# A change to a kernel

A Trainium2 kernel in raw Bass. Each change is traced through the code before it is run; then its result is given, and at the end why.

## The inputs

From the reference program:

~~~python
D_MODEL = 1024
BATCH = 1
SEQ = 512
DEPTH = 1
MEM_LEN = 256
MIX_WIDTH = D_MODEL
HGRN_WIDTH = MIX_WIDTH // 2
MLSTM_WIDTH = MIX_WIDTH - HGRN_WIDTH
HGRN_HEADS = 4
HGRN_HEAD_DIM = HGRN_WIDTH // HGRN_HEADS
MLSTM_HEADS = 4
MLSTM_HEAD_DIM = MLSTM_WIDTH // MLSTM_HEADS
CONV_WIDTH = 5
XATTN_HEADS = 4
XATTN_HEAD_DIM = D_MODEL // XATTN_HEADS
D_FF = 4 * D_MODEL
CHUNK = 64
NORM_EPS = 1e-6
MLSTM_FGATE_BIAS = 3.0
IN_SPLITS = (HGRN_WIDTH, HGRN_WIDTH, HGRN_WIDTH, HGRN_WIDTH, HGRN_WIDTH,
             MLSTM_WIDTH, MLSTM_WIDTH, MLSTM_WIDTH, MLSTM_WIDTH,
             MLSTM_HEADS, MLSTM_HEADS, MLSTM_HEADS, MLSTM_HEADS)
D_IN = 5 * HGRN_WIDTH + 4 * MLSTM_WIDTH + 4 * MLSTM_HEADS
ATT_HEADS = 8
ATT_KV_HEADS = 2
ATT_HEAD_DIM = 64
ATT_GROUP = ATT_HEADS // ATT_KV_HEADS
ATT_Q_DIM = ATT_HEADS * ATT_HEAD_DIM
ATT_KV_DIM = ATT_KV_HEADS * ATT_HEAD_DIM
WINDOW = 128
ATT_BLOCK = 128
ROPE_DIM = ATT_HEAD_DIM // 4
ROPE_THETA = 500000.0
GLA_HEADS = 4
EPS = 1e-6
def setup_inputs(seed=0):
    out = dict(first_inputs(seed))
    for name, value in second_inputs(seed + 1).items():
        if name != "x":
            out[name + "_2"] = value
    return out
def setup_inputs(seed=0):
    import zlib
    import numpy as np
    out = dict(_drawn_inputs(seed))
    spreads = {}
    factors = {'norm_xattn': 7.923,
     'norm_mem': 4.104,
     'mlstm_conv_b': 5.558,
     'attn_sink_2': 57.519,
     'norm_ple_2': 3.007}
    for name, (base, spread) in spreads.items():
        noise = np.random.default_rng([zlib.crc32(name.encode()), seed]).standard_normal(out[name].shape)
        drawn = base * np.exp(spread * noise) if base else spread * noise
        out[name] = __import__('jax').numpy.asarray(drawn.astype(out[name].dtype))
    for name, factor in factors.items():
        out[name] = (out[name] * factor).astype(out[name].dtype)
    return out
~~~

## The kernel

This version passes the check below. Parts that the changes do not touch are left out, as marked.

~~~python
from contextlib import ExitStack
from itertools import chain
import numpy as np
import concourse.bass as bass
from concourse import mybir
ALU = mybir.AluOpType
ACT = mybir.ActivationFunctionType
F32 = mybir.dt.float32
F32R = mybir.dt.float32r
I32 = mybir.dt.int32
AX = mybir.AxisListType
P = 128
S = 512
D = 1024
ST = S // P
KT = D // P
# ... lines 17 to 19 left out
C = 128
# ... lines 21 to 23 left out
NE = 16
CAP = 2 * S // NE
PAIRS = NE // 2
RING = 16
XPANEL = 2048
PANEL = 4096
ARENA = 26960
# ... lines 31 to 34 left out
LEFT, RIGHT = (0, 1, 2, 3), (4, 5, 6, 7)
STAGES = [("norm_mix", KT), ("proj_h", 20), ("gz", 1), ("hgrn", HG_OPS, LEFT), ("proj_m", 16, RIGHT),
          ("conv0", 4, LEFT), ("norm_mem", KT, LEFT), ("conv1", 4, LEFT), ("xk0", 4, RIGHT), ("gates", 1, (4,)),
          ("xk1", 4, (5, 6, 7, 4)), ("xv", 4, RIGHT), ("spread", 2 * H, (0, 1)), ("mlstm", H * 2 * ST, (2, 3)),
          ("turn_a", 4, RIGHT), ("turn_b", 4, RIGHT), ("out1", 8),
          ("norm_x", KT), ("xqkv", 8), ("xscore", 16), ("xturn", 8),
          ("xpv", 8), ("xout", 8), ("norm_mlp", KT), ("up0", 16), ("down0", 8), ("up1", 16), ("down1", 8),
# ... lines 42 to 50 stand in the diff
           (("mix_g", "hgrn_norm", 0, 4), ("mix_g2", "mlstm_norm", 0, 4), ("gla_g", "gla_norm_2", 0, 8),
            ("bias_f", "gla_gate_bias_fwd_2", 0, 4), ("bias_b", "gla_gate_bias_bwd_2", 0, 4)))
BASE, BANK, USE = {}, [], []
_uses = [0] * 8
for _name, _count, *_where in STAGES:
    BASE[_name] = len(BANK)
# ... lines 57 to 65 left out
def build(nc, ctx, A, out):
    def sb(name, shape, dt=F32):
        return ctx.enter_context(nc.sbuf_tensor(name, shape, dt))
    x_keep = nc.dram_tensor("x_keep", (S, D), F32, kind="Internal").ap()
    p_keep = nc.dram_tensor("p_keep", (P, 8 * 512), F32, kind="Internal").ap()
    def sem(name):
        return ctx.enter_context(nc.semaphore(name))
    arena_at = -(-nc.sbuf_base // 32) * 32
    arena = sb("arena", [P, ARENA])
    arena_r = nc.alloc_sbuf_tensor_at("arena_r", [P, ARENA], F32R, offset=arena_at)
    X = sb("X", [P, ST, D])
    shared_at = -(-nc.sbuf_base // 32) * 32
# ... lines 78 to 84 stand in the diff
    levels_m = sb("levels_m", [P, 2, len(LEVELS), 64])
    tri = sb("tri", [P, 3, P])
    band = sb("band", [P, 3, P])
    iota = sb("iota", [P, CAP])
    PT = sb("PT", [P, 2, P])
# ... lines 90 to 92 left out
    small = sb("small", [P, 256])
    banks = [ctx.enter_context(nc.psum_tensor(f"bank{i}", [P, S], F32)) for i in range(8)]
    class Area:
        def __init__(self, at=0, of=None):
            self.at, self.of = at, arena if of is None else of
        def take(self, *dims):
            n = int(np.prod(dims))
            a = self.of[:, self.at:self.at + n]
            self.at += n
            assert self.at <= ARENA, self.at
            if len(dims) == 1:
                return a
            names = "abcdef"[:len(dims)]
            return a.rearrange(f"p ({' '.join(names)}) -> p {' '.join(names)}", **dict(zip(names, dims)))
# ... lines 107 to 111 left out
    def S_(name):
        if name not in sems:
            sems[name] = sem(name)
        return sems[name]
    def bank_claim(pe, n):
        if USE[n]:
            pe.wait_ge(bank_free[BANK[n]], USE[n])
        return banks[BANK[n]]
    def bank_ready(ins, n):
        ins.then_inc(bank_full[BANK[n]], 1)
    def bank_written(eng, n):
        eng.wait_ge(bank_full[BANK[n]], USE[n] + 1)
    def bank_take(eng, n):
        bank_written(eng, n)
        return banks[BANK[n]]
    def bank_release(ins, n):
        ins.then_inc(bank_free[BANK[n]], 1)
    def bank_done(eng, n):
        eng.wait_ge(bank_free[BANK[n]], USE[n] + 1)
    def release_own(eng, ins, n):
        bank_release(ins, n)
        bank_done(eng, n)
# ... lines 134 to 142 left out
    PB = {}
    own_signals = split_count = 0
    part_used = sem("part_used")
    def add(w, c0, n, base, groups=4, k0=0, kt=KT, closes=True, split=True):
# ... lines 147 to 150 left out
        for q in range(count):
            last = closes and q == count - 1
            src = w[0, (k0 + q * kp) * P:(k0 + (q + 1) * kp) * P, c0:c0 + n].rearrange("(k p) n -> p k n", p=P)
# ... lines 154 to 160 left out
    def stage(name, w, cols, base=None, **kw):
        PB[name] = len(panels)
# ... lines 163 to 176 left out
    for half in range(2):
# ... lines 178 to 215 left out
        for name, _, _, count in COLUMNS[which]:
# ... lines 217 to 219 left out
    def par(name, i):
        which, c = COL[name]
        return PT[:, which, c + i:c + i + 1]
# ... lines 223 to 232 left out
    MIX = a.take(ST, D)
# ... lines 234 to 254 left out
    CIN = X.rearrange("p j (a s) -> p (j a) s", s=S)
# ... lines 256 to 274 left out
    XS = MIX
    mean8 = small[:, 224:240].rearrange("p (w i j) -> p w i j", w=2, i=2)
    var = small[:, 240:248].rearrange("p (w j) -> p w j", w=2)
    inv = small[:, 248:256].rearrange("p (w j) -> p w j", w=2)
    eps_ = small[:, 17:18]
    def first_act(act):
        act.wait_ge(S_("consts"), 1)
        act.activation(small[:, 19:20], eps_, ACT.Sqrt)
        for j in range(ST + 1):
            if j < ST:
                act.wait_ge(S_("x_in%d" % j), 16)
                act.activation(XS[:, j, :], X[:, j, :], ACT.Square, scale=1.0 / 32.0, accum_out=mean8[:, 0, 0, j:j + 1]).then_inc(S_("first_sq"), 1)
            if j:
                act.wait_ge(S_("first_sq"), j)
                act.activation(var[:, 0, j - 1:j], mean8[:, 0, 0, j - 1:j], ACT.Sqrt, bias=eps_).then_inc(S_("first_sd"), 1)
# ... lines 290 to 292 left out
    def first_dve(dve, link):
        for j in range(ST):
            dve.wait_ge(S_("first_sd"), j + 1)
            link(dve.reciprocal(inv[:, 0, j:j + 1], var[:, 0, j:j + 1]))
            dve.tensor_scalar(XS[:, j, :], X[:, j, :], inv[:, 0, j:j + 1], None, ALU.mult).then_inc(S_("first_xs"), 1)
# ... lines 298 to 300 left out
    def first_pe(pe):
        pe.wait_ge(S_("ident"), 1)
        for j in range(ST):
            pe.wait_ge(S_("first_xs"), j + 1)
            for d in range(KT):
                bank = bank_claim(pe, BASE["norm_mix"] + d)
# ... lines 307 to 361 stand in the diff
                bank_done(act, added[i * ST + j])
                last = act.activation(half(XS, j, i), half(X, j, i), ACT.Square, scale=1.0 / 32.0, accum_out=mean8[:, 0, i, j:j + 1])
            if i:
                last.then_inc(S_("late_sq"), 1)
            for d in range(4 * i, 4 * i + 4):
                evac_hi(act, base + d, XTS[:, 0, d, :], par(gain, d))
    def late_root(act, k):
        act.wait_ge(S_("late_ms"), k)
        act.activation(var[:, 0], var[:, 0], ACT.Sqrt, bias=eps_).then_inc(S_("late_sd"), 1)
# ... lines 371 to 378 left out
    def late_sum(dve, link, k):
        dve.wait_ge(S_("late_sq"), k)
        return dve.tensor_tensor(var[:, 0], mean8[:, 0, 0], mean8[:, 0, 1], ALU.add)
# ... lines 382 to 389 left out
    def add_scaled(dve, n, j, i):
        bank = bank_take(dve, n)
        return dve.scalar_tensor_tensor(half(X, j, i), bank[:, :], inv[:, 0, j:j + 1], half(X, j, i), ALU.mult, ALU.add)
    def keep_busy(pe, n, count):
        bank = bank_claim(pe, n)
        for _ in range(count):
            pe.matmul(bank[:, :], ident[:, :], ones[:, :], start=True, stop=True)
    def fused_pe(pe, tag, base, spare):
# ... lines 398 to 405 stand in the diff
            bank_ready(ins, base + d)
    def final_mix_act(act, added):
        act.activation(small[:, 19:20], eps_, ACT.Sqrt)
        for i in range(2):
            for j in range(ST):
                bank_done(act, added + i * ST + j)
                act.activation(SQX[:, j, :], half(X, j, i), ACT.Square, scale=1.0 / 32.0, accum_out=mean8[:, 0, i, j:j + 1])
                act.wait_ge(S_("xg"), i * ST + j + 1)
                last = act.activation(SQG[:, j, :], half(XS, j, i), ACT.Square, scale=1.0 / 32.0, accum_out=mean8[:, 1, i, j:j + 1])
            last.then_inc(S_("final_sq"), 1)
            act.wait_ge(S_("final_sq"), i + 1)
        act.wait_ge(S_("fused_ms"), fth("n5"))
        act.activation(var, var, ACT.Sqrt).then_inc(S_("fused_sd"), 1)
        act.wait_ge(S_("fused_r"), fth("n5"))
        for i in range(2):
            act.activation(half(XS, ST - 1, i), half(XS, ST - 1, i), ACT.Copy, scale=inv[:, 1, ST - 1:ST]).then_inc(S_("fused_xa"), 1)
        for d in range(KT):
            evac_hi(act, BASE["norm_mix2"] + d, XTS[:, 0, d, :], par("norm_mix_2", d))
    def final_mix_dve(dve, link, added):
        dve.wait_ge(S_("nf_in"), 16)
        for i in range(2):
            for j in range(ST):
                n = added + i * ST + j
                release_own(dve, add_scaled(dve, n, j, i), n)
                dve.tensor_tensor(half(XS, j, i), half(X, j, i), bc[:, i * 512:(i + 1) * 512], ALU.mult).then_inc(S_("xg"), 1)
# ... lines 431 to 433 left out
        dve.scalar_tensor_tensor(var[:, 1], var[:, 0], EPS, var[:, 1], ALU.mult, ALU.add).then_inc(S_("fused_ms"), 1)
        dve.wait_ge(S_("fused_sd"), fth("n5"))
        dve.reciprocal(inv, var).then_inc(S_("fused_r"), 1)
        dve.wait_ge(S_("fused_r"), fth("n5"))
        for i in range(2):
            for j in range(ST - 1):
                last = dve.tensor_scalar(half(XS, j, i), half(XS, j, i), inv[:, 1, j:j + 1], None, ALU.mult)
# ... lines 441 to 443 left out
        for j in range(ST):
            last = dve.scalar_tensor_tensor(X[:, j, :], X[:, j, :], inv[:, 0, j:j + 1], bc[:, 0:D], ALU.mult, ALU.mult)
# ... lines 446 to 455 left out
    def product(pe, w, x, fm, toks=S, cn=512, ready=None):
        for _ in product_steps(pe, w, x, fm, toks, cn, ready):
            pass
    def product_steps(pe, w, x, fm, toks=S, cn=512, ready=None):
        panel = panels[w]
        for p in panel["parts"]:
            part = parts[p]
            if part["split"]:
                pe.wait_ge(S_("w_split"), part["split"])
                halves = [h.rearrange("p (k n) -> p k n", k=part["kp"]) for h in split_slot(p)]
                pairs = ((0, 0), (0, 1), (1, 0))
            else:
                pe.wait_ge(raw_full[p % 4], 16 * (p // 4 + 1))
                halves = [raw(p).rearrange("p (k n) -> p k n", k=part["kp"])]
                pairs = ((0, 0),)
            for kk in range(part["kp"] if ready is not None else 0):
                if isinstance(ready, Hidden):
                    pe.wait_ge(S_("ht_lo"), ready.first + part["k0"] + kk + 1)
                else:
                    bank_done(pe, ready[part["k0"] + kk])
            for g in range(panel["groups"]):
                n = panel["base"] + g
                opens = p == panel["parts"][0] and not (w > 0 and not panels[w - 1]["closes"])
                bank = bank_claim(pe, n) if opens else banks[BANK[n]]
                for kk in range(part["kp"]):
                    k = part["k0"] + kk
                    for a, b in pairs:
                        if fm:
                            W_, x_ = halves[a][:, kk, g * P:(g + 1) * P], x[b][:, k, 0:toks]
                            dst = bank[:, 0:toks]
                        else:
                            j, c0 = g % ST, g // ST * 512
                            x_, W_ = halves[a][:, kk, c0:c0 + cn], x[b][:, k, j * P:(j + 1) * P]
                            dst = bank[:, 0:cn]
                        first = opens and kk == 0 and (a, b) == (0, 0)
                        final = part["bank"] is not None and kk == part["kp"] - 1 and (a, b) == pairs[-1]
                        ins = pe.matmul(dst, W_, x_, start=first, stop=final)
                if part["bank"] is not None:
                    bank_ready(ins, n)
                elif g == panel["groups"] - 1:
                    ins.then_inc(part_used, 1)
                yield
    both_of = lambda t, *at: [t[:, b][at] if at else t[:, b] for b in range(2)]
    XB = [XTS[:, b] for b in range(2)]
    split_turn = [0]
    def split_parts_of(pool, link, name, count=None, skip=0, takes_over=False):
# ... lines 502 to 538 left out
    def run_steps(steps, count):
        for _ in range(count):
            next(steps, None)
# ... lines 542 to 548 left out
    def evac_hi(act, n, dst, gain=1.0, toks=S):
        bank = bank_take(act, n)
        act.activation(dst, bank[:, 0:toks], ACT.Copy, scale=gain).then_inc(S_("x_hi"), 1)
        turned["act"] += 1
    def evac_lo(dve, n, dst, hi, gain=1.0, toks=S):
        turned["dve"] += 1
        dve.wait_ge(S_("x_hi"), turned["dve"])
        bank_release(dve.scalar_tensor_tensor(dst, banks[BANK[n]][:, 0:toks], gain, hi.bitcast(F32), ALU.mult, ALU.subtract), n)
    def add_dve(dve, added):
        for i in range(2):
            for j in range(ST):
                n = added[i * ST + j]
                bank = bank_take(dve, n)
                xs = X[:, j, i * 512:(i + 1) * 512]
                bank_release(dve.tensor_tensor(xs, bank[:, :], xs, ALU.add), n)
    hg_order = [("own", 0, 0)]
    for m in range(2 * ST + 1):
        last = m % ST == ST - 1
# ... lines 567 to 820 left out
        for _ in steps:
# ... lines 822 to 827 left out
        bank = bank_claim(pe, n)
# ... lines 829 to 833 left out
        steps = chain(*(product_steps(pe, PB["xv"] + i, MEMTS, fm=False) for i in range(2)))
# ... lines 835 to 869 left out
        steps = product_steps(pe, PB["out1"], XB, fm=False, ready=turned)
# ... lines 871 to 875 left out
        for _ in steps:
# ... lines 877 to 951 left out
        bank = bank_take(act, n)
        for i, dst in enumerate((ATM, ETM)):
# ... lines 954 to 1124 left out
    SQG = a.take(ST, 512)
# ... lines 1126 to 1143 left out
    PRO = a.take(3, ST, 384)
    a = Area(sco_at)
    AQ = a.take(ST, 8, 64)
    KDUP = a.take(ST, 2, 2, 64)
# ... lines 1148 to 1159 left out
    GR = [bc[:, :].rearrange("p (j x) -> p j x", j=ST), Area(ST * D).take(ST, 512)]
    SGG = X.rearrange("p j (a s) -> p (j a) s", s=S)
    GTS = Area(ST * D + 2 * H * S, arena_r).take(2, KT, S)
    a = Area(ST * D)
    AFF = a.take(ST, NE)
    SLOT = a.take(ST, NE)
# ... lines 1166 to 1169 left out
    AOH = a.take(S)
    oht_at = a.at
    a.take(2, S)
    hidt_at = a.at
# ... lines 1174 to 1179 stand in the diff
    AFS = [small[:, 20 + i:21 + i] for i in range(2)]
    b = Area(xg_at)
    AFT = b.take(S)
    WRK = b.take(S)
# ... lines 1184 to 1190 stand in the diff
    ring = inner[0:6] + outer[4:8] + outer[2:4] + outer[0:2] + inner[6:8]
    assert len(ring) == RING
    out2 = [BASE["out2a"] + j for j in range(4)] + [BASE["out2b"] + j for j in range(4)]
    ple = [BASE["ple_a"] + j for j in range(3)] + [BASE["ple_b"] + j for j in range(2)] + [BASE["ple_c"] + j for j in range(3)]
# ... lines 1195 to 1199 left out
    SQF = arena[:, ring_at + 2 * XPANEL:ring_at + 4 * XPANEL].rearrange("p (i j d) -> p i j d", i=2, j=ST)
# ... lines 1201 to 1236 left out
    def attn_pe(pe, steps):
        at = rope_steps
        for op, (what, h, x) in enumerate(att_order):
# ... lines 1240 to 1252 left out
            else:
                for i in range(3):
                    bank_done(pe, att_bank["turn", h, i])
                for i, (n, kb) in enumerate(att_pairs):
                    first = i == 0 or att_pairs[i - 1][0] != n
                    last = i == len(att_pairs) - 1 or att_pairs[i + 1][0] != n
# ... lines 1259 to 1290 left out
    def attn_dve(dve, link):
        dve.memset(SCO[:, :, 0, 0:P], NEG)
        link(dve.memset(SCO[:, :, ST - 1, 2 * P:3 * P], NEG))
        for h in range(NH + 3):
# ... lines 1295 to 1312 left out
            if 1 <= h <= NH:
# ... lines 1314 to 1317 left out
                for n in range(ST):
                    last = dve.tensor_scalar(PRO[:, v % 3, n, :], PRO[:, v % 3, n, :], att_cell(head_r, v)[:, n:n + 1], None, ALU.mult)
# ... lines 1320 to 1335 left out
    def gla_pe(pe, steps):
        run_steps(steps, gla_first)
        for k, (what, m, x) in enumerate(gla_order):
# ... lines 1339 to 1348 left out
            elif what == "out":
# ... lines 1350 to 1353 left out
                for h in range(2 * x, 2 * x + 2):
                    dst = bank[:, (h % 2) * 256:(h % 2 + 1) * 256]
# ... lines 1356 to 1367 left out
    def gla_evacuate(act, done, steps_done):
        while done[0] < 12 and 16 * (done[0] // 4) + 12 + done[0] % 4 < steps_done:
# ... lines 1370 to 1372 left out
            dst = SGG[:, i, :] if i < 8 else GR[0][:, i - 8, :]
# ... lines 1374 to 1437 left out
    def gla_dve(dve, link):
        for m in range(2 * ST + 1):
# ... lines 1440 to 1471 left out
            for h in range(H):
                n = gla_bank["state", m - 1, h // 2]
                bank = bank_take(dve, n)
                src = bank[:, (h % 2) * 256:(h % 2 + 1) * 256]
# ... lines 1476 to 1486 left out
        for half in range(2):
            dve.wait_ge(S_("gr"), half + 1)
            for c in range(ST):
                for h in range(2 * half, 2 * half + 2):
                    o = GO[:, c, h * 256:(h + 1) * 256]
                    last = dve.scalar_tensor_tensor(o, o, head_r[:, 4 * c + h:4 * c + h + 1], GR[half][:, c, (h % 2) * 256:(h % 2 + 1) * 256], ALU.mult, ALU.mult)
# ... lines 1493 to 1495 left out
    def gla_turn(pe, half):
        pe.wait_ge(S_("gla_o"), half + 1)
# ... lines 1498 to 1518 left out
    x_bank = {x: BASE["experts"] + n for n, x in enumerate(x_order)}
# ... lines 1520 to 1524 left out
    def expert_load(sp, q):
        e, c, w, i = q % 2, q // 2 % 4, q // 8 % 3, q // 24
        src = A[("w_exp_gate_2", "w_exp_up_2", "w_exp_down_2")[w]][0, 2 * i + e].rearrange("(p c r) n -> c p (r n)", c=4, r=2)[c]
        if q >= RING:
            sp.wait_ge(S_("x_used"), (q - RING) // 2 + 1)
        sp.dma_start(ring[q % RING], src).then_inc(panels_full[q // 2 % (RING // 2)], 16)
# ... lines 1531 to 1538 stand in the diff
                k = 2 * c + kk
                for h in range(2):
                    for e in range(2):
                        stay = HIDT[:, k, x_rows(e)] if name == "y" else XG[:, k, x_rows(e)]
                        panel = ring[x_panel(i, w, c, e) % RING].rearrange("p (k n) -> p k n", k=2)
# ... lines 1544 to 1548 left out
            else:
                ins.then_inc(bank_full[BANK[x_bank[name, i, 1]]], 1)
# ... lines 1551 to 1561 left out
    def expert_gather(pe, i, half):
        if i == PAIRS:
            return
        pe.wait_ge(S_("oh"), i + 1)
        n = x_bank["x", i, half]
        bank = bank_claim(pe, n)
        for dd in range(4):
            d = 4 * half + dd
            for j in range(ST):
                ins = pe.matmul(bank[:, dd * P:(dd + 1) * P], XS[:, j, d * P:(d + 1) * P], OH[:, j].rearrange("p e c -> p (e c)"),
                                start=j == 0, stop=j == ST - 1)
        bank_ready(ins, n)
        if half == 0:
            return
        n = x_bank["o", i, 0]
        bank = bank_claim(pe, n)
        pe.wait_ge(S_("aoh"), i + 1)
        for j in range(ST):
# ... lines 1580 to 1586 stand in the diff
            expert_scatter(pe, i - 1)
        expert_product(pe, "u", 1, i)
        expert_gather(pe, i + 1, 0)
        pe.wait_ge(S_("hid"), 2 * i + 2)
        for h in range(2):
            n = x_bank["t", i, h]
# ... lines 1593 to 1599 left out
    def expert_act(act, i):
        for h in range(2):
            n = x_bank["g", i, h]
            bank = bank_take(act, n)
            act.activation(eights(HG, h), in_order(bank[:, :]), ACT.Silu).then_inc(S_("silu"), 1)
            act.wait_ge(S_("silu"), 2 * i + h + 1)
            act.sem_inc(bank_free[BANK[n]], 1)
# ... lines 1607 to 1611 left out
        for h in range(2):
            n = x_bank["y", i, h]
            bank = bank_take(act, n)
            act.activation(YPS[0][:, h * 512:(h + 1) * 512], bank[:, :], ACT.Copy, scale=AFS[i % 2]).then_inc(S_("yp_hi"), 1)
    def expert_choice(dve, i):
# ... lines 1617 to 1619 left out
        dve.tensor_tensor(OH, iota[:, :].unsqueeze(1).unsqueeze(1).to_broadcast(cells),
                          SLOT[:, :, 2 * i:2 * i + 2].unsqueeze(3).to_broadcast(cells), ALU.is_equal).then_inc(S_("oh"), 1)
# ... lines 1622 to 1624 left out
    def expert_gathered(dve, i):
# ... lines 1626 to 1628 left out
        for half in range(2):
            n = x_bank["x", i, half]
            bank = bank_take(dve, n)
            gain = PT[:, which, c0 + 4 * half:c0 + 4 * half + 4].unsqueeze(2).to_broadcast([P, 4, P])
            bank_release(dve.tensor_tensor(XG[:, 4 * half:4 * half + 4, :], bank[:, :].rearrange("p (d c) -> p d c", d=4), gain, ALU.mult), n)
        n = x_bank["o", i, 0]
        bank = bank_take(dve, n)
# ... lines 1636 to 1655 left out
    def ple_product(pe, g):
        bank = bank_claim(pe, ple[g])
        for k in range(2):
            ins = pe.matmul(bank[:, :], PTT[:, k, g % ST * P:(g % ST + 1) * P], WP[:, k, g // ST * 512:g // ST * 512 + 512], start=k == 0, stop=k == 1)
        bank_ready(ins, ple[g])
    def ple_evacuate(act, g):
        bank = bank_take(act, ple[g])
        bank_release(act.activation(PS_[g], bank[:, :], ACT.Copy), ple[g])
    @block.gpsimd
    def _(pool):
        link = Chain(pool, "pool_own")
# ... lines 1667 to 1737 left out
    def _(pe):
# ... lines 1739 to 1743 left out
        steps = chain(*(product_steps(pe, PB["proj_m"] + i, XB, fm=i < 2) for i in range(4)))
        hg_pe(pe, steps)
        mix_pe(pe, steps)
        steps = product_steps(pe, PB["out1"] + 1, XB, fm=False)
        run_steps(steps, 8)
        late_pe(pe, eight("out1"), BASE["norm_x"], 0)
        for _ in steps:
            pass
        steps = product_steps(pe, PB["xqkv"], XB, fm=True, ready=eight("norm_x"))
        run_steps(steps, 4)
        late_pe(pe, eight("out1"), BASE["norm_x"], 1)
        for _ in steps:
# ... lines 1756 to 1777 left out
        steps = product_steps(pe, PB["xout"] + 1, XB, fm=False)
        run_steps(steps, 8)
        late_pe(pe, eight("xout"), BASE["norm_mlp"], 0)
        for _ in steps:
            pass
        for half_ in range(2):
# ... lines 1784 to 1799 left out
        steps = chain(*(product_steps(pe, PB["proj_g"] + i, XB, fm=i < 2) for i in range(4)))
        run_steps(steps, rope_steps)
        pe.wait_ge(S_("roped"), 1)
        for i in range(6):
            n = BASE["turn_qk"] + i
            bank = bank_claim(pe, n)
            for j in range(ST):
                src = (AQ[:, j, 2 * i:2 * i + 2, :].rearrange("p h x -> p (h x)") if i < 4
# ... lines 1808 to 1814 left out
        steps = chain(*(product_steps(pe, PB["gatt"] + i, XB, fm=True) for i in range(2)))
# ... lines 1816 to 1821 left out
        for _ in steps:
# ... lines 1823 to 1825 left out
        steps = chain(*(product_steps(pe, PB["proj_r"] + i, XB, fm=i < 2) for i in range(4)))
# ... lines 1827 to 1829 left out
        for _ in steps:
            pass
        steps = product_steps(pe, PB["ygla"], [GTS[:, b] for b in range(2)], fm=True, ready=eight("turn_gla"))
        run_steps(steps, 6)
        gla_turn(pe, 1)
        for _ in steps:
            pass
        product(pe, PB["ygla"] + 1, [GTS[:, b] for b in range(2)], fm=True)
        product(pe, PB["out2"], XB, fm=False, ready=eight("ygla"))
        pe.wait_ge(S_("p_in"), 16)
        for k in range(2):
            n = BASE["turn_p"] + k
            bank = bank_claim(pe, n)
# ... lines 1843 to 1862 stand in the diff
        bank = bank_claim(pe, n)
# ... lines 1864 to 1886 stand in the diff
            expert_pe(pe, i)
        bank_done(pe, x_bank["o", PAIRS - 1, 0])
        expert_scatter(pe, PAIRS - 1)
        late_pe(pe, last_scatter, BASE["norm_ple"], 0)
        steps = product_steps(pe, PB["ple_gate"], XB, fm=False, ready=eight("norm_ple"))
        run_steps(steps, 4)
        late_pe(pe, last_scatter, BASE["norm_ple"], 1)
        for _ in steps:
# ... lines 1895 to 1897 left out
    def _(act):
        link = Chain(act, "act_own")
# ... lines 1900 to 1904 left out
        act.activation(CS_, ANG[:, 0], ACT.Sin, scale=0.5).then_inc(S_("sin"), 1)
# ... lines 1906 to 1909 left out
        for d in range(2):
# ... lines 1911 to 1919 left out
            act.activation(t, t, ACT.Ln, bias=1.0).then_inc(S_("ln_h"), 1)
# ... lines 1921 to 1962 left out
        for half_ in range(2):
# ... lines 1964 to 1974 left out
        bank = bank_take(act, BASE["z"])
# ... lines 1976 to 1983 left out
        act.activation(OTS[:, 0], OT, ACT.Copy).then_inc(S_("ot_hi"), 1)
        for d in range(2):
# ... lines 1986 to 1991 left out
            act.activation(GT, GT, ACT.Ln, bias=1.0).then_inc(S_("ln_g"), 1)
# ... lines 1993 to 2000 left out
        for i in range(8):
            n = BASE["ygla"] + i
            act.wait_ge(S_("y_sum"), i + 1)
            act.activation(XTS[:, 0, i, :], banks[BANK[n]][:, :], ACT.Copy).then_inc(S_("y_hi"), 1)
        act.dma_start(X[:, :, :], x_keep.rearrange("(j p) d -> p j d", p=P)).then_inc(S_("x_back"), 16)
        act.dma_start(PIN[:, :, :], A["p_2"][0].rearrange("a (j p) d -> p (a j) d", p=P)).then_inc(S_("p_in"), 16)
        act.dma_start(WP[:, :, :], A["w_ple_2"][0].rearrange("(k p) n -> p k n", p=P)).then_inc(S_("wp_in"), 16)
        act.dma_start(WR[:, :, :], A["router_weights"].rearrange("p (k n) -> p k n", k=KT)).then_inc(S_("wr_in"), 16)
        act.dma_start(bc[:, D:2 * D], A["norm_final_2"].partition_broadcast(P)).then_inc(S_("gain_in"), 16)
        for k in range(2):
# ... lines 2011 to 2022 stand in the diff
        act.dma_start(p_keep[:, 0:6 * 512], arena[:, hidt_at:hidt_at + 6 * 512]).then_inc(S_("p_kept"), 16)
        act.dma_start(p_keep[:, 6 * 512:8 * 512], bc[:, 0:D]).then_inc(S_("p_kept"), 16)
        act.wait_ge(S_("p_kept"), 32)
# ... lines 2026 to 2033 stand in the diff
                    n = BASE["ple_gate"] + ST * i + j
                    bank = bank_take(act, n)
                    bank_release(act.activation(half(PG, j, i), bank[:, :], ACT.Sigmoid, scale=inv[:, 0, j:j + 1]), n)
                elif i and j == ST:
                    act.activation(small[:, 19:20], eps_, ACT.Sqrt)
                if j >= 2:
                    act.wait_ge(S_("x_ple"), i * ST + j - 1)
                    last = act.activation(SQF[:, i, j - 2, :], half(X, j - 2, i), ACT.Square, scale=1.0 / 32.0, accum_out=mean8[:, 0, i, j - 2:j - 1])
        last.then_inc(S_("end_sq"), 1)
        act.wait_ge(S_("end_ms"), 1)
        act.activation(var[:, 0], var[:, 0], ACT.Sqrt, bias=eps_).then_inc(S_("end_sd"), 1)
        act.wait_ge(S_("end_r"), 1)
        for j in range(2):
            act.activation(X[:, j, :], XS[:, j, :], ACT.Copy, scale=inv[:, 0, j:j + 1]).then_inc(S_("y_act"), 1)
            act.wait_ge(S_("y_act"), j + 1)
            act.dma_start(out.rearrange("a (j p) d -> p (a j) d", p=P)[:, j, :], X[:, j, :]).then_inc(S_("stored"), 16)
    @block.vector
    def _(dve):
        link = Chain(dve, "dve_own")
        freq = (500000.0 ** (-np.arange(0, 16, 2, dtype=np.float32) / np.float32(16))).astype(np.float32)
        dve.wait_ge(S_("zeroed"), 1)
        dve.memset(eps_, EPS).then_inc(S_("consts"), 1)
# ... lines 2056 to 2079 left out
        for d in range(2):
# ... lines 2081 to 2085 left out
            for h in range(H):
                z = CH[:, d, h].rearrange("p c x -> p (c x)")
                last = dve.tensor_tensor_scan(z, chunk_mask[:, :], z, 0.0, ALU.mult, ALU.add)
# ... lines 2089 to 2100 left out
        bank = bank_take(dve, n)
        bank_release(dve.tensor_scalar(GZ, bank[:, :], gbias, None, ALU.add), n)
        for k in HKL:
            last = dve.memset(k, 0.0)
# ... lines 2105 to 2133 left out
        for half_ in range(2):
# ... lines 2135 to 2176 left out
        for u in range(2):
            last = dve.tensor_copy(KDUP[:, :, :, u, :], ks)
# ... lines 2179 to 2187 left out
        for d in range(2):
# ... lines 2189 to 2191 left out
            dve.sem_inc(S_("gt_used"), 1)
            for h in range(H):
                z = CG[:, d, h].rearrange("p c x -> p (c x)")
                last = dve.tensor_tensor_scan(z, chunk_mask[:, :], z, 0.0, ALU.mult, ALU.add)
# ... lines 2196 to 2208 left out
        for i in range(9):
# ... lines 2210 to 2212 left out
                dve.tensor_tensor(bank[:, :], bank[:, :], MERGED[:, i, :], ALU.add).then_inc(S_("y_sum"), 1)
            if i:
                n = BASE["ygla"] + i - 1
                dve.wait_ge(S_("y_sum"), i)
# ... lines 2217 to 2231 stand in the diff
        dve.tensor_tensor(AFF[:, :, :], AFF[:, :, :], sm_c[:, 0:ST].unsqueeze(2).to_broadcast([P, ST, NE]), ALU.mult).then_inc(S_("aff"), 1)
        n = BASE["affT"]
        bank = bank_take(dve, n)
        release_own(dve, dve.tensor_copy(WRK[0:NE, :], bank[0:NE, :]), n)
# ... lines 2236 to 2254 stand in the diff
        def gained(j, i):
            return dve.tensor_tensor(half(XS, j, i), half(X, j, i), gain[:, i * 512:(i + 1) * 512], ALU.mult)
        for i in range(2):
            for j in range(ST):
                bank_done(dve, BASE["ple_gate"] + ST * i + j)
                link(dve.tensor_tensor(half(PG, j, i), half(PG, j, i), PP[:, i, j, :], ALU.mult))
                dve.tensor_tensor(half(X, j, i), half(X, j, i), half(PG, j, i), ALU.add).then_inc(S_("x_ple"), 1)
# ... lines 2262 to 2269 left out
        dve.tensor_tensor(var[:, 0], mean8[:, 0, 0], mean8[:, 0, 1], ALU.add).then_inc(S_("end_ms"), 1)
        link(gained(1, 1))
        dve.wait_ge(S_("end_sd"), 1)
        dve.reciprocal(inv[:, 0], var[:, 0]).then_inc(S_("end_r"), 1)
        dve.wait_ge(S_("end_r"), 1)
        for j in range(2, ST):
            dve.scalar_tensor_tensor(X[:, j, :], X[:, j, :], inv[:, 0, j:j + 1], gain, ALU.mult, ALU.mult).then_inc(S_("y_dve"), 1)
    @block.sync
    def _(sp):
        x = A["x"].rearrange("a (j p) d -> p (a j) d", p=P)
        for j in range(ST):
            sp.dma_start(X[:, j, :], x[:, j, :]).then_inc(S_("x_in%d" % j), 16)
# ... lines 2282 to 2317 left out
        for j in range(2, ST):
            sp.wait_ge(S_("y_dve"), j - 1)
            sp.dma_start(y[:, j, :], X[:, j, :]).then_inc(S_("stored"), 16)
# ... lines 2321 to 2328 left out
def kernel(**inputs):
# ... lines 2330 to 2334 left out
    arrays, args = {}, {}
    for name in _INS:
        a = _np.ascontiguousarray(inputs[name])
        arrays[f"in_{name}"] = a
        args[name] = nc.dram_tensor(f"in_{name}", a.shape, _mybir.dt.from_np(a.dtype), kind="ExternalInput").ap()
# ... lines 2340 to 2342 left out
        for _, name, first, count in COLUMNS[which]:
# ... lines 2344 to 2346 left out
    for q in range(4):
        cols[32 * q:32 * q + 4, 1, P - 1] = arrays["in_b_in"][0, 4608 + 4 * q:4612 + 4 * q]
    gw, zw = (_np.zeros((P, KT, P), _np.float32) for _ in range(2))
    for q in range(4):
        gw[:, :, 32 * q:32 * q + 4] = arrays["in_w_in"][0, :, 4608 + 4 * q:4612 + 4 * q].reshape(KT, P, 4).transpose(1, 0, 2)
# ... lines 2352 to 2358 stand in the diff
        arrays[f"in_{name}"] = a.reshape(P, -1)
        args[name] = nc.dram_tensor(f"in_{name}", arrays[f"in_{name}"].shape, _mybir.dt.float32, kind="ExternalInput").ap()
    arrays["in_columns"] = cols.reshape(P, 2 * P)
    args["columns"] = nc.dram_tensor("in_columns", (P, 2 * P), _mybir.dt.float32, kind="ExternalInput").ap()
# ... lines 2363 to 2366 left out
~~~

## The check

Each version is built for the chip and then run in the instruction-level simulator with its race detector on. The run must end, and the outputs must be finite and agree with the reference within bounds. A version can fail by a data race, a semaphore race, a deadlock, NaN or inf, wrong values, a read of memory that it has not written, or a refusal by the build. The simulator fills memory that was never written with NaN and refuses most reads of bytes that still belong to an earlier tile. The race detector takes semaphore waits and drains, with what follows from them, as order. Queue order serves between TensorE's matmuls and transposes, except in the row-tile case below; on another engine it does not order a compute instruction's write after an earlier compute instruction's read, whatever the distance. It also counts as data races, when nothing orders them, two engines on one PSUM bank and 32-partition quadrant, reads included; two matmuls from different row tiles of one tiling mode into one bank and quadrant; and two Pool instructions in which different Q7 cores both read or both write the same 16 partitions, the cores being counted from each operand's start partition. A wait on an engine's compute instruction covers its earlier compute instructions. Most reads of SBUF or PSUM bytes last written under another tensor's name are refused, padding included.

## Change 1, to the kernel above

~~~diff
--- before.py
+++ after.py
@@ -42,9 +42,9 @@
           ("norm_mix2", KT), ("proj_a", 8), ("z", 1), ("turn_qk", 6, LEFT), ("attn", 8 * 8, LEFT), ("proj_g", 8, RIGHT),
           ("proj_v", 8, RIGHT), ("alpha", 8, LEFT), ("gatt", 8, RIGHT), ("yatt", 8), ("gla", GLA_OPS, LEFT),
           ("proj_r", 8 + 8, RIGHT), ("turn_gla", KT),
-          ("ygla", 8), ("out2a", 4, LEFT), ("turn_p", 2, (6, 7)), ("out2b", 4, RIGHT), ("ple_a", 3, (0, 1, 2)),
-          ("norm_ffn", KT, RIGHT), ("router", 2, (3, 4)), ("ple_b", 2, (0, 1)), ("affT", 1, (4,)), ("ple_c", 3, (5, 6, 7)),
-          ("slotT", 1, (2,)), ("experts", 19 * PAIRS), ("norm_ple", KT), ("ple_gate", 8)]
+          ("ygla", 8), ("out2a", 4, LEFT), ("turn_p", 2, (6, 7)), ("out2b", 4, RIGHT), ("norm_ffn", KT), ("ple_a", 3, (0, 1, 2)),
+          ("router", 2, (3, 4)), ("ple_b", 2, (0, 1)), ("affT", 1, (4,)), ("ple_c", 3, (5, 6, 7)),
+          ("slotT", 1, (2,)), ("slots", 1, (3,)), ("experts", 19 * PAIRS), ("norm_ple", KT), ("ple_gate", 8)]
 COLUMNS = ((("norm_mix", "norm_mix", 0, 8), ("norm_xattn", "norm_xattn", 0, 8), ("norm_mem", "norm_mem", 0, 8), ("norm_mlp", "norm_mlp", 0, 8),
             ("norm_mix_2", "norm_mix_2", 0, 8), ("norm_ffn_2", "norm_ffn_2", 0, 8), ("norm_ple_2", "norm_ple_2", 0, 8),
             ("b_qf", "b_in", 0, 12), ("b_mqk", "b_in", 2560, 8), ("conv_w", "mlstm_conv_w", 0, 40), ("conv_b", "mlstm_conv_b", 0, 8)),
@@ -78,7 +78,6 @@
     shared = sb("shared", [P, 4 * PANEL])
     shared_r = nc.alloc_sbuf_tensor_at("shared_r", [P, 4 * PANEL], F32R, offset=shared_at)
     XTS = shared_r[:, 0:2 * PANEL].rearrange("p (b k s) -> p b k s", b=2, k=KT)
-    XT = shared[:, 0:PANEL].rearrange("p (k s) -> p k s", k=KT)
     ident = sb("ident", [P, P])
     ones = sb("ones", [P, S])
     chunk_mask = sb("chunk_mask", [P, 4 * CW])
@@ -307,55 +306,47 @@
                 ins = pe.transpose(bank[:, j * P:(j + 1) * P], XS[:, j, d * P:(d + 1) * P], ident[:, :])
                 if j == ST - 1:
                     bank_ready(ins, BASE["norm_mix"] + d)
-    FUSED = ("n5", "n6")
+    FUSED = ("n5",)
     fth = lambda tag: FUSED.index(tag) + 1
     half = lambda x, j, i: x[:, j, i * 512:(i + 1) * 512]
     eight = lambda name: range(BASE[name], BASE[name] + 8)
     eights = lambda x, i: x.rearrange("t (k p) -> t p k", k=KT)[:, 64 * i:64 * i + 64, :]
     in_order = lambda x: x.rearrange("t (p k) -> t p k", k=KT)
-    def fused_act(act, tag, added, gain, dst, base, whole=False):
+    def router_act(act, added):
         act.activation(small[:, 19:20], eps_, ACT.Sqrt)
         for i in range(2):
             for j in range(ST):
                 bank_done(act, added[i * ST + j])
                 last = act.activation(half(XS, j, i), half(X, j, i), ACT.Square, scale=1.0 / 32.0, accum_out=mean8[:, 0, i, j:j + 1])
-        last.then_inc(S_("fused_sq"), 1)
-        act.wait_ge(S_("fused_ms"), fth(tag))
-        act.activation(var[:, 0], var[:, 0], ACT.Sqrt, bias=eps_).then_inc(S_("fused_sd"), 1)
-        act.wait_ge(S_("fused_r"), fth(tag))
+            if i:
+                last.then_inc(S_("late_sq"), 1)
+            for d in (4 * i, 4 * i + 2):
+                bank = bank_take(act, BASE["norm_ffn"] + d)
+                bank_release(act.activation(XTN[d], bank[:, :], ACT.Copy, scale=par("norm_ffn_2", d)), BASE["norm_ffn"] + d)
+        late_root(act, 2)
+        act.activation(small[:, 19:20], eps_, ACT.Exp)
+    def scale_rows(act, j):
         for i in range(2):
-            src, dst_ = half(X, ST - 1, i), half(XS, ST - 1, i)
-            if whole:
-                src, dst_ = in_order(src), eights(XS[:, ST - 1, :], i)
-            act.activation(dst_, src, ACT.Copy, scale=inv[:, 0, ST - 1:ST]).then_inc(S_("fused_xa"), 1)
-        if whole:
-            for d in range(0, KT, 2):
-                bank = bank_take(act, base + d)
-                bank_release(act.activation(dst[:, d, :], bank[:, :], ACT.Copy, scale=par(gain, d)), base + d)
-            return
-        for d in range(KT):
-            evac_hi(act, base + d, dst[:, 0, d, :], par(gain, d))
-    def fused_dve(dve, link, tag, added, gain, dst, base, whole=False):
-        add_dve(dve, added)
-        dve.wait_ge(S_("fused_sq"), fth(tag) - 1)
-        dve.tensor_tensor(var[:, 0], mean8[:, 0, 0], mean8[:, 0, 1], ALU.add).then_inc(S_("fused_ms"), 1)
-        dve.wait_ge(S_("fused_sd"), fth(tag))
-        dve.reciprocal(inv[:, 0], var[:, 0]).then_inc(S_("fused_r"), 1)
-        dve.wait_ge(S_("fused_r"), fth(tag))
+            act.activation(eights(XS[:, j, :], i), in_order(half(X, j, i)), ACT.Copy, scale=inv[:, 0, j:j + 1]).then_inc(S_("rows_scaled"), 1)
+    def router_dve(dve, link, added):
         for i in range(2):
-            for j in range(ST - 1):
-                src, dst_ = half(X, j, i), half(XS, j, i)
-                if whole:
-                    src, dst_ = in_order(src), eights(XS[:, j, :], i)
-                last = dve.tensor_scalar(dst_, src, inv[:, 0, j:j + 1], None, ALU.mult)
-            last.then_inc(S_("fused_xs"), 1)
-        if whole:
-            for d in range(1, KT, 2):
-                bank = bank_take(dve, base + d)
-                bank_release(dve.tensor_scalar(dst[:, d, :], bank[:, :], par(gain, d), None, ALU.mult), base + d)
-            return
-        for d in range(KT):
-            evac_lo(dve, base + d, dst[:, 1, d, :], dst[:, 0, d, :], par(gain, d))
+            for j in range(ST):
+                n = added[i * ST + j]
+                bank = bank_take(dve, n)
+                bank_release(dve.tensor_tensor(half(X, j, i), bank[:, :], half(X, j, i), ALU.add), n)
+            for d in (4 * i + 1, 4 * i + 3):
+                bank = bank_take(dve, BASE["norm_ffn"] + d)
+                bank_release(dve.tensor_scalar(XTN[d], bank[:, :], par("norm_ffn_2", d), None, ALU.mult), BASE["norm_ffn"] + d)
+        late_sum(dve, link, 3).then_inc(S_("late_ms"), 1)
+    def router_turn(pe, added, i):
+        for j in range(ST):
+            bank_done(pe, added[i * ST + j])
+            for d in range(4 * i, 4 * i + 4):
+                n = BASE["norm_ffn"] + d
+                bank = bank_claim(pe, n) if j == 0 else banks[BANK[n]]
+                ins = pe.transpose(bank[:, j * P:(j + 1) * P], X[:, j, d * P:(d + 1) * P], ident[:, :])
+                if j == ST - 1:
+                    bank_ready(ins, n)
     def late_act(act, added, gain, base):
         for i in range(2):
             for j in range(ST):
@@ -398,8 +389,8 @@
         keep_busy(pe, base, spare)
         for d in range(KT):
             if d % 4 == 0:
-                pe.wait_ge(S_("fused_xs"), 2 * fth(tag) - (1 - d // 4 if tag != "n6" else 0))
-                pe.wait_ge(S_("fused_xa"), 2 * fth(tag) - (1 - d // 4 if tag != "n6" else 0))
+                pe.wait_ge(S_("fused_xs"), 2 * fth(tag) - (1 - d // 4))
+                pe.wait_ge(S_("fused_xa"), 2 * fth(tag) - (1 - d // 4))
             bank = bank_claim(pe, base + d)
             for j in range(ST):
                 ins = pe.transpose(bank[:, j * P:(j + 1) * P], XS[:, j, d * P:(d + 1) * P], ident[:, :])
@@ -1174,6 +1165,7 @@
     HIDT = a.take(KT, P)
     yp_at = a.at
     a.take(2, D)
+    XTN = [arena[:, hidt_at + 1024 + S * d:hidt_at + 1024 + S * d + S] for d in range(4)] + [shared[:, S * d:S * d + S] for d in range(4, KT)]
     OHT = [arena_r[:, oht_at + S * i:oht_at + S * i + S] for i in range(2)]
     YPS = [arena_r[:, yp_at + D * i:yp_at + D * i + D] for i in range(2)]
     HG = bc[:, 0:D]
@@ -1184,7 +1176,7 @@
     b = Area(aoh_at)
     WR = b.take(KT, 32)
     TOP = b.take(8)
-    SLT = Area(oht_at).take(S)
+    PICK = Area(oht_at).take(ST, NE)
     ring_at = a.at
     inner = [a.take(XPANEL) for _ in range(8)]
     outer = [shared[:, i * XPANEL:(i + 1) * XPANEL] for i in range(8)]
@@ -1531,8 +1523,8 @@
     def expert_product(pe, name, w, i):
         banks_ = [bank_claim(pe, x_bank[name, i, h]) for h in range(2)]
         for c in range(4):
-            if name == "y" and c % 2 == 0:
-                bank_done(pe, x_bank["t", i, c // 2])
+            if c % 2 == 0 and name != "u":
+                bank_done(pe, x_bank["t" if name == "y" else "x", i, c // 2])
             q = x_panel(i, w, c, 0)
             pe.wait_ge(panels_full[q // 2 % (RING // 2)], 32 * (q // RING + 1))
             for kk in range(2):
@@ -1580,7 +1572,6 @@
             ins = pe.transpose(bank[:, j * P:(j + 1) * P], AOH[:, j * P:(j + 1) * P], ident[:, :])
         bank_ready(ins, n)
     def expert_pe(pe, i):
-        bank_done(pe, x_bank["x", i, 1])
         expert_product(pe, "g", 0, i)
         if i:
             bank_done(pe, x_bank["o", i - 1, 0])
@@ -1843,20 +1834,23 @@
             for j in range(ST):
                 ins = pe.transpose(bank[:, j * P:(j + 1) * P], PIN[:, j, k * P:(k + 1) * P], ident[:, :])
             bank_ready(ins, n)
-        product(pe, PB["out2"] + 1, XB, fm=False)
+        steps = product_steps(pe, PB["out2"] + 1, XB, fm=False)
+        run_steps(steps, 6)
+        router_turn(pe, out2, 0)
+        for _ in steps:
+            pass
+        router_turn(pe, out2, 1)
         for k in range(2):
             bank_done(pe, BASE["turn_p"] + k)
         pe.wait_ge(S_("wp_in"), 16)
-        for g in range(3):
-            ple_product(pe, g)
-        fused_pe(pe, "n6", BASE["norm_ffn"], 0)
+        ple_product(pe, 0)
         pe.wait_ge(S_("wr_in"), 16)
         n = BASE["router"]
         bank = bank_claim(pe, n)
         for k in range(KT):
             bank_done(pe, BASE["norm_ffn"] + k)
             g = k % 4
-            ins = pe.matmul(bank[32 * g:32 * g + 32, :], WR[:, k, :], XT[:, k, :], start=k < 4, stop=k >= 4)
+            ins = pe.matmul(bank[32 * g:32 * g + 32, :], WR[:, k, :], XTN[k], start=k < 4, stop=k >= 4)
         bank_ready(ins, n)
         bank_done(pe, n)
         n = BASE["router"] + 1
@@ -1864,23 +1858,33 @@
         for j in range(ST):
             ins = pe.matmul(bank[:, j * NE:(j + 1) * NE], AFT[:, j * P:(j + 1) * P], PT[:, 1, 48:48 + NE], start=True, stop=True)
         bank_ready(ins, n)
-        for g in range(3, 5):
-            ple_product(pe, g)
+        ple_product(pe, 1)
         pe.wait_ge(S_("aff"), 1)
         n = BASE["affT"]
         bank = bank_claim(pe, n)
         for j in range(ST):
             ins = pe.transpose(bank[0:NE, j * P:(j + 1) * P], AFF[:, j, :], ident[:, :])
         bank_ready(ins, n)
-        for g in range(5, 8):
+        for g in range(2, 8):
             ple_product(pe, g)
-        keep_busy(pe, BASE["slotT"], 11)
-        pe.wait_ge(S_("slt"), 1)
+        keep_busy(pe, BASE["slotT"], 2)
+        pe.wait_ge(S_("picks"), 1)
         n = BASE["slotT"]
         bank = bank_claim(pe, n)
         for j in range(ST):
-            ins = pe.transpose(bank[:, j * NE:(j + 1) * NE], SLT[0:NE, j * P:(j + 1) * P], ident[0:NE, 0:NE])
+            ins = pe.transpose(bank[:, j * NE:(j + 1) * NE], WRK[0:NE, j * P:(j + 1) * P], ident[0:NE, 0:NE])
         bank_ready(ins, n)
+        pe.wait_ge(S_("picks"), 2)
+        n = BASE["slots"]
+        bank = bank_claim(pe, n)
+        pe.matmul(bank[:, 0:ST * NE], tri[:, 0, :], PICK, start=True, stop=False)
+        for j in range(ST - 1):
+            later = bank[:, (j + 1) * NE:ST * NE].rearrange("p (j e) -> p j e", e=NE)
+            ins = pe.matmul(later, ones[:, 0:P], PICK[:, j:j + 1, :].to_broadcast([P, ST - 1 - j, NE]), start=False, stop=j == ST - 2)
+        bank_ready(ins, n)
+        pe.wait_ge(S_("rows_scaled"), 2 * ST)
+        for half_ in range(2):
+            expert_gather(pe, 0, half_)
         for half_ in range(2):
             expert_gather(pe, 0, half_)
         for i in range(PAIRS):
@@ -2011,12 +2015,15 @@
             n = BASE["turn_p"] + k
             bank = bank_take(act, n)
             bank_release(act.activation(PTT[:, k, :], bank[:, :], ACT.Copy), n)
-        fused_act(act, "n6", out2, "norm_ffn_eights", XT, BASE["norm_ffn"], whole=True)
-        for g in range(3):
-            ple_evacuate(act, g)
+        router_act(act, out2)
+        ple_evacuate(act, 0)
         act.wait_ge(S_("rmax"), 1)
         act.activation(AFF[:, :, :], AFF[:, :, :], ACT.Exp).then_inc(S_("rexp"), 1)
-        for g in range(3, 8):
+        ple_evacuate(act, 1)
+        for j in range(ST):
+            scale_rows(act, j)
+            ple_evacuate(act, 2 + j)
+        for g in range(2 + ST, 8):
             ple_evacuate(act, g)
         act.drain().then_inc(S_("p_out"), 1)
         act.wait_ge(S_("p_out"), 1)
@@ -2026,8 +2033,8 @@
         for i in range(PAIRS):
             expert_act(act, i)
         late_act(act, last_scatter, "norm_ple_2", BASE["norm_ple"])
-        late_root(act, 2)
-        act.wait_ge(S_("late_r"), 1)
+        late_root(act, 3)
+        act.wait_ge(S_("late_r"), 2)
         for i in range(2):
             for j in range(ST + 2):
                 if j < ST:
@@ -2217,15 +2224,18 @@
                 dve.wait_ge(S_("y_hi"), i)
                 bank_release(dve.tensor_tensor(XTS[:, 1, i - 1, :], banks[BANK[n]][:, :], XTS[:, 0, i - 1, :].bitcast(F32), ALU.subtract), n)
         dve.wait_ge(S_("x_back"), 16)
-        fused_dve(dve, link, "n6", out2, "norm_ffn_eights", XT, BASE["norm_ffn"], whole=True)
+        router_dve(dve, link, out2)
         n = BASE["router"]
         bank = bank_take(dve, n)
         bank_release(dve.tensor_copy(AFT, bank[:, :]), n)
+        dve.wait_ge(S_("late_sd"), 2)
+        dve.reciprocal(inv[:, 0], var[:, 0]).then_inc(S_("late_r"), 1)
         n = BASE["router"] + 1
         logits = bank_take(dve, n)[:, 0:ST * NE].rearrange("p (j e) -> p j e", j=ST)
         link(dve.tensor_reduce(sm_a[:, 0:ST], logits, AX.X, ALU.max))
         release_own(dve, dve.tensor_tensor(AFF[:, :, :], logits, sm_a[:, 0:ST].unsqueeze(2).to_broadcast([P, ST, NE]), ALU.subtract), n)
-        dve.sem_inc(S_("rmax"), 1)
+        dve.wait_ge(S_("late_r"), 1)
+        dve.tensor_tensor(AFF[:, :, :], AFF[:, :, :], inv[:, 0, :].unsqueeze(2).to_broadcast([P, ST, NE]), ALU.mult).then_inc(S_("rmax"), 1)
         dve.wait_ge(S_("rexp"), 1)
         link(dve.tensor_reduce(sm_b[:, 0:ST], AFF[:, :, :], AX.X, ALU.add))
         link(dve.reciprocal(sm_c[:, 0:ST], sm_b[:, 0:ST]))
@@ -2236,19 +2246,22 @@
         for r in range(CAP // 8):
             link(dve.max(TOP[0:NE, :], WRK[0:NE, :]))
             link(dve.match_replace(WRK[0:NE, :], TOP[0:NE, :], WRK[0:NE, :], -1.0))
-        link(dve.tensor_scalar(WRK[0:NE, :], WRK[0:NE, :], 0.0, None, ALU.is_lt))
-        link(dve.tensor_tensor_scan(AFT[0:NE, :], ones[0:NE, :], WRK[0:NE, :], 0.0, ALU.mult, ALU.add))
-        dve.tensor_tensor(SLT[0:NE, :], AFT[0:NE, :], WRK[0:NE, :], ALU.mult).then_inc(S_("slt"), 1)
+        dve.sem_inc(S_("picks"), 1)
         n = BASE["slotT"]
         bank = bank_take(dve, n)
-        release_own(dve, dve.tensor_copy(SLOT[:, :, :], bank[:, 0:ST * NE].rearrange("p (j e) -> p j e", j=ST)), n)
+        bank_release(dve.tensor_scalar(PICK, bank[:, 0:ST * NE].rearrange("p (j e) -> p j e", j=ST), 0.0, None, ALU.is_lt), n)
+        bank_done(dve, n)
+        dve.sem_inc(S_("picks"), 1)
+        n = BASE["slots"]
+        bank = bank_take(dve, n)
+        release_own(dve, dve.tensor_tensor(SLOT[:, :, :], bank[:, 0:ST * NE].rearrange("p (j e) -> p j e", j=ST), PICK, ALU.mult), n)
         expert_choice(dve, 0)
         expert_gathered(dve, 0)
         for i in range(PAIRS):
             expert_dve(dve, i)
         late_dve(dve, last_scatter, "norm_ple_2", BASE["norm_ple"])
-        late_sum(dve, link, 3).then_inc(S_("late_ms"), 1)
-        dve.wait_ge(S_("late_sd"), 2)
+        late_sum(dve, link, 4).then_inc(S_("late_ms"), 1)
+        dve.wait_ge(S_("late_sd"), 3)
         dve.reciprocal(inv[:, 0], var[:, 0]).then_inc(S_("late_r"), 1)
         dve.wait_ge(S_("pp_in"), 16)
         gain = bc[:, D:2 * D]
@@ -2352,7 +2365,7 @@
     for i in range(2):
         zw[:, :, 32 * i:32 * i + 16] = arrays["in_w_in_2"][0, :, 3840 + 16 * i:3856 + 16 * i].reshape(KT, P, 16).transpose(1, 0, 2)
     rw = _np.zeros((P, KT, 32), _np.float32)
-    rw[:, :, 0:NE] = arrays["in_w_router_2"][0].reshape(P, KT, NE)
+    rw[:, :, 0:NE] = arrays["in_w_router_2"][0].reshape(KT, P, NE).transpose(1, 0, 2)
     for g in range(4):
         cols[32 * g:32 * g + NE, 1, 48:48 + NE] = _np.eye(NE, dtype=_np.float32)
     for name, a in (("g_weights", gw), ("z_weights", zw), ("router_weights", rw)):
~~~

### Trace

1. The diff in order.
   - STAGES: `norm_ffn` moves ahead of `ple_a` and loses its RIGHT restriction; a `slots` use on bank 3 is added.
   - `XT` is dropped.
   - `fused_act`/`fused_dve` become `router_act`, `scale_rows`, `router_dve`, `router_turn`; "n6" leaves FUSED; semaphores `late_sq`, `late_ms`, `rows_scaled`.
   - `fused_pe` waits lose the "n6" case.
   - `XTN` gives eight [P, 512] tiles: four at `hidt_at + 1024`, four in `shared` columns 2048 to 4095.
   - `SLT` becomes `PICK` at `oht_at`.
   - `expert_product` takes the x-bank waits for "g"; `expert_pe` loses its own.
   - PE: the order of turns, ple products, router, slotT, slots; a wait on `rows_scaled` and two lines that call `expert_gather`.
   - ACT: ple evacuations reordered; late counts raised.
   - DVE: softmax scaled by `inv`, the picks, the slot product; late counts raised.
   - Host: router weights in (k p) order.

2. Turn and adds. PE runs six steps of the second out2 product, then `router_turn(pe, out2, 0)`. It waits `bank_done(pe, added[j])` for the out2a uses, and DVE's adds release those. DVE then takes norm_ffn d=1 and 3, ACT d=0 and 2; each needs only PE's turn 0. For i=1 DVE adds out2b, which PE finishes in `for _ in steps`, before turn 1. Does any engine wait on a later line of another? PE turn 0 needs DVE's i=0 adds; DVE's d=1,3 need PE turn 0; DVE's i=1 adds need the remaining steps. The chain runs forward, so there is no cycle in the printed lines. How norm_ffn's eight banks are numbered is in left-out lines.

3. Late counts. `late_sq` had the end wait at 3, so two earlier increments exist; the router makes the third (`late_sum(dve, link, 3)`) and the end the fourth. `late_root(act, 2)` meets the router's `late_ms`, and the end uses 3. `late_sd` 2 and 3 and `late_r` 1 and 2 follow. `inv` is written by DVE after `late_sd` 2; ACT's `scale_rows` comes after its wait on `rmax`, which DVE increments after waiting `late_r` 1. Closed by `dve.wait_ge(S_("late_r"), 1)`.

4. XTN bytes. `HIDT` is 1024 columns at `hidt_at` and the next 2048 are `yp_at`'s, so XTN[0..3] fills the latter. XTN[4..7] lies over XTS half 0, k=4..7. Could ACT overwrite XTS while the out2 product reads it? The d=4..7 evacuations need `bank_ready` from turn 1, after all out2 matmuls on PE, whose starts and ends are in order by the Trainium skill's TensorE page. Closed for that read. The save `p_keep[:, 0:6 * 512]` from `hidt_at` suggests PS_[2] onward shares XTN[0..3], though PS_ itself is left out. Under that placement ple 2 is evacuated after `rmax`, which needs router + 1, which PE issues after the router matmuls. That order holds too.

5. Router and ple order. PE does `ple_product(pe, 0)`, the router, `ple_product(pe, 1)`, affT, ple 2 to 7. ACT evacuates 0, waits `rmax`, exponentiates, then 1, then 2 to 5 among the row scalings, and 6 and 7 after them. `aff` needs `rexp`, which ACT increments before evacuating 1. Bank 0's second ple use waits for ple 0, already evacuated. No stall appears.

6. Picks. DVE ends the rounds with `link(dve.match_replace(...))` and `dve.sem_inc(S_("picks"), 1)`. PE transposes `WRK` into slotT; DVE writes `PICK`, waits `bank_done`, and increments to 2. PE's matmul opens with `start=True` over 64 columns, then adds into later columns with `start=False`: columns 16–63, 32–63, 48–63. The broadcast operand steps 0 in a free dimension while partitions remain in dim 0, so it respects the operand rule. PICK was written under the same arena name. DVE multiplies the bank by PICK, with only one PSUM tensor, as the PSUM page requires. The orientation of `tri[:, 0, :]` is in left-out lines.

7. Row scaling. ACT writes XS through `scale_rows`, eight increments of `rows_scaled`; PE waits `2 * ST` = 8 before the gather. The earlier squares into XS are covered, since DVE's `late_sum` waited `late_sq` and ACT later waited on its results. Closed.

8. The gather. The new text is
   `pe.wait_ge(S_("rows_scaled"), 2 * ST)` / `for half_ in range(2): expert_gather(pe, 0, half_)`, followed by the context lines `for half_ in range(2): expert_gather(pe, 0, half_)`. Is that doubling only a display effect? The hunk header says 23 old and 33 new lines. There are 17 context lines, 6 removed and 16 added: 17+6=23 and 17+16=33. Both loops stand in the new code, so pair 0 is gathered twice.

9. Running the second loop. First loop: half 0 waits `oh` ≥ 1, claims x,0,0, fills it, bank_full rises to USE+1. Half 1 fills x,0,1, then waits `aoh` ≥ 1 and fills o,0,0 by transposes. Second loop, half 0: `oh` ≥ 1 is already met, and `bank_claim` waits `bank_free >= USE[n]`, the count already met the first time. It does not ask for USE+1. So PE writes x,0,0 again with `start=j == 0`, then x,0,1, then o,0,0, with no wait for the reader.

10. Does something else order the readers? DVE's `expert_gathered(dve, 0)` does `bank_take` on x,0,0, satisfied by the first fill, then reads the bank with `dve.tensor_tensor(XG[...], bank...)` and releases it. PE's second loop contains no `bank_done`. Could the `aoh` wait stand after those reads? The increment is in left-out lines, but this need not be settled: for o,0,0 the first fill already follows `aoh`, DVE's take of o follows that fill, and the second o write waits only on `oh`, `aoh` and `bank_free` at their old values. DVE's read of o after `bank_take(dve, n)` is thus unordered with PE's rewrite of the same bank and quadrants. The same bank on two engines is also the collision the PSUM page describes.

11. Later effects. Each of those banks' `bank_full` count is one too high, so the next use's `bank_written` passes a fill early, and readers run beside PE writes again. The waits are all ≥, so an excess count does not itself hang. The fault is one of order.

12. Remaining: `expert_product` for "g" waits x,i,0 at c=0 and x,i,1 at c=2, matching k=2c+kk below and above 4. The host reshape to (KT, P, NE) matches `X[:, j, d * P:(d + 1) * P]` in `router_turn`.

13. Weighing. Steps 2 to 7 give no earlier failure in the printed lines. The doubled gather leaves PE's second writes to x,0,* and o,0,0 unordered with DVE's reads, certain for o on every schedule because no wait lies between. The forecast is a data race on a PSUM bank at the start of the experts.

Verdict before the run: it fails with a data race (chance of passing: 3 in 100).

### Result

The version failed with a data race.

~~~text
PsumBankConflict: PSUM bank conflict (core 0): PE WRITE(bank0) and the earlier DVE READ(bank0) both use PSUM bank 0, partitions 0-31, and nothing orders them: the earlier instruction is DVE instruction #1004 and engine PE is only synchronized with DVE instructions through #1003.
Prior Instruction I-14399 : DVE TensorTensor wait:S[bank_full0]>=91 out=[dt.float32@arena_set+4224:[[26960, 128], [1, 512]]] in=[dt.float32@bank0_set:[[512, 128], [1, 512]], dt.float32@PT_set+160:[[256, 128], [1, 4], [0, 128]]] op=AluOpType.mult  update:S[bank_free0]++1
Current Instruction I-8749 :  PE Matmult wait:S[bank_free0]>=90 out=[dt.float32@bank0_set:[[512, 128], [1, 128]]] in=[dt.float32@arena_set+5248:[[26960, 128], [1, 128]], dt.float32@arena_set:[[26960, 128], [1, 128]]] start_tensor_calc=True stop_tensor_calc=False tile_size=(128, 128) tile_position=(0, 0) 
~~~

## Trying a fix

Steps 8 to 10 found this fault. In the message, PE's Matmult with start True is the second loop's rewrite of x,0,0 in bank 0. Its claim accepts the old `bank_free0` 90, while DVE instruction #1004, admitted by `bank_full0` 91, still reads the bank.

~~~diff
--- before.py
+++ after.py
@@ -1886,6 +1886,4 @@
         for half_ in range(2):
             expert_gather(pe, 0, half_)
-        for half_ in range(2):
-            expert_gather(pe, 0, half_)
         for i in range(PAIRS):
             expert_pe(pe, i)
~~~

One loop remains behind the wait on `rows_scaled`. Pair 0 then fills x,0,0, x,0,1 and o,0,0 once, so each bank's full and free counts agree with `USE` again. No count or space is added. The remaining risk is a second fault hidden until now, such as a load by the sync engine over `XTN` or the left-out placement of `PS_`. The printed orders look sound, so a pass is likely. Chance of passing: 90 in 100.

The patched version passed the check.

The run confirms that the second gather alone stood between this version and a pass under the check; the patched version was not run on a chip. The patch cures the fault: each fill of pair 0 is made once, behind the wait on `rows_scaled`. It gives up no overlap and no part of the change. Removing the earlier of the two identical loops would give the same code.

## Why change 1 failed

The deciding rule is the check's: two engines on one PSUM bank and quadrant need an order, reads included. A claim waits for the fixed count `USE[n]`, so it guards one fill per use number. The passing kernel's single gather loop for pair 0 protected these lines.

A chip would be exposed too (not run): the PSUM page gives `PSUM_COLLISION`, with wrong read data, if the accesses coincide. Besides, each extra `bank_ready` leaves `bank_full` one too high, so by the code a later reader of that bank can pass before its fill, whatever the timing of this pair.

The trace in hindsight. Step 8 decided it, by recounting the hunk; steps 9 and 10 hold as well. Step 10 rested its certainty on the `o` bank and left `x` open because the `aoh` increment is in left-out lines. The message settles that: the reported pair is on `x` half 0. Step 4's placement of `PS_`, step 2's norm_ffn banks and step 6's `tri` orientation rested on left-out lines; the patched version keeps all three as they were and passes. The early pass of later readers in step 11 was not seen in a run; the patched version lacks the excess count.

To carry over. When a patch adds a producer call beside an existing one, count the fills that end in `bank_ready` per use number: a claim that waits for a fixed `USE[n]` guards the bank only up to the first `bank_ready`, and a repeated fill after it, with its own `bank_ready` and no `bank_done` between, neither waits for the reader nor leaves the full count right.
